# A change to a kernel

A Trainium2 kernel in raw Bass. Each change is traced through the code before it is run; then its result is given, and at the end why.

## The inputs

From the reference program:

~~~python
D_MODEL = 1024
BATCH = 1
SEQ = 512
DEPTH = 2
DEC_BATCH = 8
DEC_SEQ = 16
PAST_LEN = 256
CHUNK = 64
N_EVEN = (DEPTH + 1) // 2
N_ODD = DEPTH // 2
RMS_EPS = 1e-6
LN_EPS = 1e-5
CONF_DIM = 512
CONF_WIDTH = 31
SSD_HEADS = 8
SSD_HEAD_DIM = 64
SSD_DIM = SSD_HEADS * SSD_HEAD_DIM
SSD_STATE = 128
SSD_GROUPS = 2
SSD_CONV = 4
SSD_XBC = SSD_DIM + 2 * SSD_GROUPS * SSD_STATE
SSD_CHUNK = CHUNK
EV_PROJ = 2 * CONF_DIM + SSD_DIM + SSD_XBC + SSD_HEADS
EV_MIX = CONF_DIM + SSD_DIM
SC_DIM = 512
SC_WIDTH = 3
FOX_HEADS = 8
FOX_HEAD_DIM = 64
FOX_DIM = FOX_HEADS * FOX_HEAD_DIM
Q_BLOCK = 128
OD_PROJ = 3 * SC_DIM + 3 * FOX_DIM + FOX_HEADS
OD_MIX = SC_DIM + FOX_DIM
MEM_TOKENS = 256
MEM_HEADS = 4
MEM_HEAD_DIM = 128
MEM_DIM = MEM_HEADS * MEM_HEAD_DIM
FFN_DIM = -(-8 * D_MODEL // (3 * 256)) * 256
kernel_name = 'hybrid_stream_encoder_step'
~~~

The reference program's inputs, by name, type and shape:

~~~text
x_prompt: float32 [1, 512, 1024]
x_sample: float32 [8, 16, 1024]
state_conf_conv: float32 [1, 8, 30, 512]
state_ssd_conv: float32 [1, 8, 3, 1024]
state_ssd: float32 [1, 8, 8, 64, 128]
state_sconv: float32 [1, 8, 2, 512]
cache_fox_k: float32 [1, 8, 256, 8, 64]
cache_fox_v: float32 [1, 8, 256, 8, 64]
cache_fox_logf: float32 [1, 8, 256, 8]
cache_mem_k: float32 [2, 8, 256, 4, 128]
cache_mem_v: float32 [2, 8, 256, 4, 128]
mem_prompt: float32 [1, 256, 1024]
norm_mix_g: float32 [2, 1024]
norm_cross_g: float32 [2, 1024]
norm_mem_g: float32 [2, 1024]
norm_ffn_g: float32 [2, 1024]
ev_w_in: float32 [1, 1024, 2568]
ev_w_out: float32 [1, 1024, 1024]
conf_dw_w: float32 [1, 31, 512]
conf_dw_b: float32 [1, 512]
conf_ln_g: float32 [1, 512]
conf_ln_b: float32 [1, 512]
ssd_conv_w: float32 [1, 4, 1024]
ssd_conv_b: float32 [1, 1024]
ssd_dt_bias: float32 [1, 8]
ssd_a_log: float32 [1, 8]
ssd_d: float32 [1, 8]
ssd_norm_g: float32 [1, 512]
od_w_in: float32 [1, 1024, 3080]
od_w_out: float32 [1, 1024, 1024]
sconv_w: float32 [1, 3, 512]
fox_q_norm_g: float32 [1, 64]
fox_k_norm_g: float32 [1, 64]
fox_f_bias: float32 [1, 8]
xa_wq: float32 [2, 1024, 512]
xa_wk: float32 [2, 1024, 512]
xa_wv: float32 [2, 1024, 512]
xa_wo: float32 [2, 512, 1024]
xa_q_norm_g: float32 [2, 128]
xa_k_norm_g: float32 [2, 128]
ffn_w1: float32 [2, 1024, 2816]
ffn_w3: float32 [2, 1024, 2816]
ffn_w2: float32 [2, 2816, 1024]
~~~

## The kernel

This version passes the check below. Parts that the changes do not touch are left out, as marked.

~~~python
from contextlib import ExitStack
import numpy as np
import concourse.bass as bass
from concourse import mybir
F32 = mybir.dt.float32
F32R = mybir.dt.float32r
ALU = mybir.AluOpType
ACT = mybir.ActivationFunctionType
AX_X = mybir.AxisListType.X
P = 128
D = 1024
KD = D // P
SEQ, REQ, STEP = 512, 8, 16
NS = REQ * STEP
T = SEQ + NS
PAST = 256
HID = 2816
KH = HID // P
HALF = KH // 2
KS = 6
CONF, CW = 512, 31
XBC, XW = 1024, 4
SC, SW = 512, 3
NH = 8
HD = 64
MH, MT = 4, 256
CPROMPT, CREQ = CW - 1 + SEQ, CW - 1 + STEP
CONF_ROW = CPROMPT + REQ * CREQ
XPROMPT, XREQ = XW - 1 + SEQ, XW - 1 + STEP
XBC_ROW = XPROMPT + REQ * XREQ
SPROMPT, SREQ = SW - 1 + SEQ, SW - 1 + STEP
SC_ROW = SPROMPT + REQ * SREQ
NCH = T // P
NSEG = SEQ // P + REQ
KALL = PAST + STEP
NEG = -1e30
RING = 4
WCH = 2048
LAYERS = 2
CONST = {}
def _place(table, name, n):
    table[name] = (table.get("_", 0), n)
    table["_"] = table.get("_", 0) + n
for _n, _w in (("ident", P), ("ones", P), ("half", P), ("cmask", P), ("lmask", P), ("smask", P),
               ("d8", NH), ("nd8", NH), ("sel", 4 * P), ("nd16", P), ("req", REQ), ("negwin", 240), ("r16", P), ("m16", STEP)):
    _place(CONST, _n, _w)
PAR = {}
for _n, _w in (("mix0", KD), ("mix1", KD), ("cross0", KD), ("cross1", KD), ("mem0", KD), ("mem1", KD),
               ("ffn0", KD), ("ffn1", KD), ("cw", 4 * CW), ("cb", 4), ("lng", 4), ("lnb", 4),
               ("xw", KD * XW), ("xb", KD), ("gn", 4), ("sw", 4 * SW), ("fq", 1), ("fk", 1),
               ("xq0", 1), ("xq1", 1), ("xk0", 1), ("xk1", 1), ("dskip", 4),
               ("dtb", 1), ("alog", 1), ("fb", 1), ("wdt", KD * NH), ("wf", KD * NH)):
    _place(PAR, _n, _w)
SCAN_TILES = 5 * (NCH - 1) + 4 + REQ
TILE = {}
for _n, _c in (("glu", 8), ("mk0", 4), ("mv0", 2), ("mk1", 4), ("mv1", 2), ("xbc", 8), ("dt", 1), ("z", 4),
               ("tok", 2), ("scan", SCAN_TILES), ("evout", 8),
# ... lines 58 to 72 left out
def summed(m):
    return m + 1 + (4 if m >= 24 else 0)
CHUNKS, CHUNK, PIECE0 = [], {}, {"_": 0}
def _chunks(name, count, width, ends):
    CHUNK[name] = len(CHUNKS)
    CHUNKS.extend(("w_" + name, i, width, ends(i)) for i in range(count))
def _pairs(tile):
    return lambda i: TILE0[tile] + 2 * i + 2
def _cross_ffn(l):
    _chunks("q" + l, 2, WCH, _pairs("q" + l))
    _chunks("wo" + l, 4, 4 * 256, _pairs("wo" + l))
    for half in "ab":
        for name in ("up" + l + half, "down" + l + half):
            PIECE0[name] = PIECE0["_"]
            count, width = (HALF, WCH) if name[0] == "u" else (KD, HALF * P)
            PIECE0["_"] += 2 * count
            _chunks(name, count, width, lambda i: -(PIECE0[name] + 2 * i + 2))
# ... lines 90 to 103 left out
FOX_ITEMS = [(h, qt) for h in range(NH) for qt in range(4)]
NFOX = 4 * NH + REQ
NX = 10
SCALE_X = 128 ** -0.5
def build(nc, dram):
    ctx = ExitStack()
    with ctx:
        def sb(name, shape):
            return ctx.enter_context(nc.sbuf_tensor(name, shape, F32))
        def sem(name):
            return ctx.enter_context(nc.semaphore(name))
        const = sb("const", [P, CONST["_"]])
        par = sb("par", [P, PAR["_"]])
        def cst(name, rows=P):
            o, n = CONST[name]
            return const[0:rows, o:o + n]
        def pr(name, i=0, rows=P):
            o = PAR[name][0] + i
            return par[0:rows, o:o + 1]
# ... lines 123 to 136 left out
        ARENA = 24064
        with nc.sbuf_tensor("h", [P, KD, T], F32) as h:
            with nc.sbuf_tensor("arena", [P, ARENA], F32) as arena:
                pass
        hs = ctx.enter_context(nc.sbuf_tensor("h_split", [P, 2, KD, T], F32R))
        gs = ctx.enter_context(nc.sbuf_tensor("g_split", [P, 2, HALF, T], F32R))
        ws = ctx.enter_context(nc.sbuf_tensor("w_split", [P, 2, 2, KD * P], F32R))
        assert 2 * KD * T + 2 * HALF * T + 4 * KD * P <= KD * T + ARENA
        class Region:
            def __init__(self, at=0):
                self.at = at
            def __call__(self, *shape, rows=P):
                n = int(np.prod(shape))
                v = arena[0:rows, self.at:self.at + n]
                self.at += n
                assert self.at <= ARENA, self.at
                names = "abcd"[:len(shape)]
                if len(shape) > 1:
                    v = v.rearrange(f"p ({' '.join(names)}) -> p {' '.join(names)}",
                                    **{c: s for c, s in zip(names[1:], shape[1:])})
                return v
        r = Region()
        aglu = r(4, CONF_ROW)
        xbcp = r(KD, XBC_ROW)
        scan_room = r.at
        zs = r(4, T)
        memx = arena[:, scan_room:scan_room + KD * MT].rearrange("p (k m) -> p k m", k=KD)
        acc = r(4, T)
        xbcc = r(KD, T)
        xbcc_at = r.at - KD * T
        memh = arena[:, xbcc_at:xbcc_at + LAYERS * KD * MT].rearrange("p (l k m) -> p l k m", l=LAYERS, k=KD)
        hT = r(512)
        xdt = r(512)
# ... lines 170 to 176 left out
        ysc = r(4, P)
        assert r.at <= scan_room
        r = Region(scan_room + 4 * T)
        Pm = r(NH, P)
        Ee = r(4, P)
        assert r.at <= xbcc_at
        r = Region()
        cgu = r(4, SC_ROW)
        cacc = r(4, T)
        fqk = r(8, T)
        fv = r(NCH, 512)
        kc = r(2, 4, PAST)
        vc = r(2, 2, 512)
        qblk = r(2, 640)
        flog = r(REQ, KALL, rows=NH)
        fcr = r(REQ, KALL, rows=NH)
        fcp = r(SEQ, rows=NH)
        fl = r(T, rows=NH)
        fqd = r(2, NH, STEP, rows=NH)
        r = Region()
        xq = r(4, T)
        xo = r(4, T)
        xkc = r(4, 2, MH, MT)
        xvc = r(4, 2, 2, 512)
        xqb = r(REQ, 320)
        wf = work[:, :, :].rearrange("p a b -> p (a b)")
        fP = wf[:, 0:3 * 512].rearrange("p (b m) -> p b m", b=3)
        xP = wf[:, 0:3 * 512].rearrange("p (b s m) -> p b s m", b=3, s=2)
        fPT = xPT = wf[:, 3 * 512:5 * 512].rearrange("p (b k m) -> p b k m", b=2, k=4)
        assert 5 * 512 <= 4 * T
        G = [ctx.enter_context(nc.psum_tensor(f"G{i}", [P, 1024], F32)) for i in range(2)]
        S = ctx.enter_context(nc.psum_tensor("S", [P, 2, 512], F32))
        Q = ctx.enter_context(nc.psum_tensor("Q", [P, 2, 512], F32))
        QF = Q[:, :, :].rearrange("p a b -> p (a b)")
        HT = T // 2
        GF = [G[i][:, 512 - HT:512 + HT] for i in range(2)]
        high, split = sem("high"), sem("split")
        half_used = sem("half_used")
        h_raw, h_hi = sem("h_raw"), sem("h_hi")
        const_in, x_in, mem_in, pads_in = sem("const_in"), sem("x_in"), sem("mem_in"), sem("pads_in")
        chunk_in = [sem(f"chunk_in{i}") for i in range(RING)]
        tile_done = sem("tile_done")
        read = [sem(f"read{i}") for i in range(2)]
        S_done, Q_done = sem("S_done"), sem("Q_done")
        S_read = [sem(f"S_read{i}") for i in range(2)]
        Q_read = [sem(f"Q_read{i}") for i in range(2)]
        act_self, dve_self = sem("act_self"), sem("dve_self")
        sq_ready, sq_used = sem("sq_ready"), sem("sq_used")
        stat_read, rstd_ready = sem("stat_read"), sem("rstd_ready")
        applied = sem("applied")
        mk_applied, pool_self = sem("mk_applied"), sem("pool_self")
        small_ready, outs = sem("small_ready"), sem("outs")
        conv, xconv, xbc_done = sem("conv"), sem("xconv"), sem("xbc_done")
        mixed = sem("mixed")
        dt_abs, dt_log, cs_ready, de_ready = map(sem, ("dt_abs", "dt_log", "cs_ready", "de_ready"))
        state_in, xdte_ready, gated, hT_zero = map(sem, ("state_in", "xdte_ready", "gated", "hT_zero"))
        neg_ready, prob_ready, qblk_ready = map(sem, ("neg_ready", "prob_ready", "qblk_ready"))
        keys_in = [sem(f"keys_in{i}") for i in range(2)]
        values_in = [sem(f"values_in{i}") for i in range(2)]
        xcache_in = [sem(f"xcache_in{i}") for i in range(4)]
        sc_in, flog_in, f_abs, f_log, f_ready, fcum_ready, gbc = map(
            sem, ("sc_in", "flog_in", "f_abs", "f_log", "f_ready", "fcum_ready", "gbc"))
        block = ctx.enter_context(nc.Block())
        CONV_OUTS = 8 + 16
        SCAN_OUTS = CONV_OUTS + 2 + 2
        ODD_OUTS = SCAN_OUTS + 8 + 3
        def tile_wait(eng, n):
            eng.wait_ge(tile_done, n + 1)
        def read_wait(eng, n):
            eng.wait_ge(read[n % 2], n // 2 + 1)
        def padded(buf, j, pad, prompt, req, off):
            a = buf[:, j, off:off + SEQ]
            b = buf[:, j, prompt:prompt + REQ * req].rearrange("p (r t) -> p r t", r=REQ)
            return a, b[:, :, off:off + STEP]
        def raw_tile(k):
            return (tmp, sq)[k // 2 % 2][:, k % 2, :]
        def piece(name, u, s):
            up = name[0] == "u"
            w = ring[:, (CHUNK[name] + u) % RING, 0:WCH if up else HALF * P]\
                .rearrange("p (k n) -> p k n", k=KD if up else HALF)
            src = w[:, :, s * P:(s + 1) * P] if up else w[:, s * KS:HALF if s else KS]
            KT = src.shape[1]
            parts = [ws[:, s, part, 0:KT * P].rearrange("p (k n) -> p k n", k=KT) for part in range(2)]
            return src, parts[0], parts[1]
        def runs(ap):
            return ap.rearrange("p (r t) -> p r t", r=REQ)
        @block.sync
        def _(sp):
# ... lines 265 to 267 left out
            def load(c, idx, free):
                array, _, width, _ = CHUNKS[c]
                if free is not None:
                    done, count = free
                    sp.wait_ge(done, count)
                sp.dma_start(ring[:, c % RING, 0:width], dram[array][idx].rearrange("a p n -> (a p) n"))\
                    .then_inc(chunk_in[c % RING], 16)
            def slot_free(c):
                if c < RING:
                    return None
                count = CHUNKS[c - RING][3]
                return (tile_done, count) if count > 0 else (split, -count)
            c = 0
            while c < len(CHUNKS):
                name, idx = CHUNKS[c][0][2:], CHUNKS[c][1]
                if name in PIECE0:
                    count = HALF if name[0] == "u" else KD
                    for u in range(RING):
                        load(c + u, slice(u, u + 1), slot_free(c + u))
# ... lines 287 to 300 left out
            def store(dst, src):
                pool.dma_start(dst, src).then_inc(outs, 16)
                stores[0] += 1
            def stores_landed():
                pool.wait_ge(outs, 16 * stores[0])
# ... lines 306 to 346 left out
            def cross_caches(l, after):
                tile_wait(pool, after)
                for n in range(4):
                    pool.dma_start(xkc[:, n], dram["mem_k"][l, n]).then_inc(xcache_in[n], 16)
                    pool.dma_start(xvc[:, n], dram["mem_v"][l, n]).then_inc(xcache_in[n], 16)
# ... lines 352 to 357 left out
            def fox_keys(rq):
                if rq >= 2:
                    pool.wait_ge(S_done, 2 * NCH + NX + 4 * NH + rq - 1)
                pool.dma_start(kc[:, rq % 2], dram["fox_k"][rq]).then_inc(keys_in[rq % 2], 16)
            def fox_values(rq):
                if rq >= 2:
                    tile_wait(pool, TILE0["fo"] + 4 * NH + rq - 2)
                pool.dma_start(vc[:, rq % 2], dram["fox_v"][rq]).then_inc(values_in[rq % 2], 16)
# ... lines 366 to 395 left out
        def _(pe):
            nsq, nready, nstat = [0], [0], [0]
            nS, nQ = [0, 0], [0, 0]
            def mm(out, lhsT, rhs, start, stop, **kw):
                return nc.tensor.matmul(out, lhsT, rhs, start=start, stop=stop, **kw)
            def chunk(c):
                pe.wait_ge(chunk_in[c % RING], 16 * (c // RING + 1))
                return c % RING
            def begin(n, before=None):
                pe.wait_ge(read[n % 2], n // 2 if before is None else before)
                return G[n % 2]
            def project(n, wslot, col, KT, rhs, cols=256, width=T, normed=None):
                out = begin(n)
                wide = min(512, width)
                for k in range(KT):
                    if normed is not None:
                        pe.wait_ge(applied, normed + k)
                    w = ring[:, wslot, k * cols + col:k * cols + col + P]
                    first, last = k == 0, k == KT - 1
                    m = mm(out[:, 0:wide], w, rhs(k)[:, 0:wide], first, last)
                    if width > 512:
                        m = mm(out[:, 512:width], w, rhs(k)[:, 512:width], first, last)
                m.then_inc(tile_done, 1)
            def split_product(n, slot, p, KT, rhs, before=None, normed=None, start=0, stop=True):
                if start == 0:
                    begin(n, before)
                out = GF[n % 2]
                pe.wait_ge(split, p + 1)
                for k in range(KT):
                    if normed is not None:
                        pe.wait_ge(applied, normed + k)
                    for wpart, xpart in ((0, 0), (0, 1), (1, 0)):
                        w = ws[:, slot, wpart, k * P:(k + 1) * P]
                        for f in range(2):
                            fr = slice(f * HT, (f + 1) * HT)
                            m = mm(out[:, fr], w, rhs[:, xpart, start + k, fr],
                                   k == 0 and start == 0 and wpart + xpart == 0,
                                   stop and k == KT - 1 and wpart == 1)
                m.then_inc(tile_done if stop else half_used, 1)
            def rows(buf):
                return lambda k: buf[:, k, :]
# ... lines 437 to 451 left out
            def fill_S(b):
                pe.wait_ge(S_read[b], nS[b])
                nS[b] += 1
            def fill_Q(b):
                pe.wait_ge(Q_read[b], nQ[b])
                nQ[b] += 1
            pe.wait_ge(const_in, 32)
            ones, ident = cst("ones"), cst("ident")
            def projections(name, tiles, KT, rhs, cols=256, after=None, norm=None):
                normed = APPLIED[norm] - KD + 1 if norm else None
                for n in range(tiles):
                    if n % 2 == 0:
                        s = chunk(CHUNK[name] + n // 2)
                    project(TILE0[name] + n, s, n % 2 * P, KT, rhs, cols=cols, normed=None if n else normed)
                    if after:
                        after(n)
            def lagged_stat(n):
                if n:
                    stat(n - 1, KD, ones)
            def narrow(name, wname):
                out = begin(TILE0[name])
                o = PAR[wname][0]
                for k in range(KD):
                    w = par[:, o + k * NH:o + (k + 1) * NH]
                    mm(out[0:NH, 0:512], w, h[:, k, 0:512], k == 0, k == KD - 1)
                    m = mm(out[0:NH, 512:T], w, h[:, k, 512:T], k == 0, k == KD - 1)
                m.then_inc(tile_done, 1)
            def frame_major(n, lhs, sa, sc):
                out = begin(n)
                for k in range(KD):
                    mm(out[:, 0:256], lhs(k), ring[:, sa, k * 256:(k + 1) * 256], k == 0, k == KD - 1,
                       skip_group_check=True)
                    m = mm(out[:, 256:512], lhs(k), ring[:, sc, k * 256:(k + 1) * 256], False, k == KD - 1,
                           skip_group_check=True)
                m.then_inc(tile_done, 1)
# ... lines 487 to 594 left out
            def cross_and_ffn(l):
                stat(KD - 1, KD, ones)
                projections(f"q{l}", 4, KD, rows(h), norm=f"cross{l}", after=lambda n: n and stat(0, 1, ones))
                stat(0, 1, ones)
                pe.wait_ge(applied, APPLIED[f"q{l}.3"])
                pe.wait_ge(stat_read, nstat[0])
                def scores(it):
# ... lines 602 to 605 left out
                    for sl in range(2):
                        o = S[:, b, sl * MT:(sl + 1) * MT]
                        if it < 8:
                            qt, hh = it // 2, 2 * (it % 2) + sl
                            m = mm(o, xq[:, hh, qt * P:(qt + 1) * P], mkT[:, l, hh, :], True, True)
                            continue
                        pair = 2 * (it - 8) + sl
# ... lines 613 to 618 left out
                def transposes(it):
                    b = it % 2
                    fill_Q(b)
                    pe.wait_ge(prob_ready, (NX + NFOX) * l + it + 1)
                    for k in range(4):
                        m = nc.tensor.transpose(Q[:, b, k * P:(k + 1) * P],
                                                xP[:, it % 3, k // 2, k % 2 * P:(k % 2 + 1) * P], ident)
                    m.then_inc(Q_done, 1)
                def values(it):
# ... lines 628 to 630 left out
                    for sl in range(2):
# ... lines 632 to 638 left out
                        for e in range(2):
                            for hh in range(MH):
                                at = e * 64 + hh * STEP
                                for kh in range(2):
                                    m = mm(out[:, sl * P + at:sl * P + at + STEP],
                                           xvc[:, pair, e, kh, hh * P:(hh + 1) * P],
                                           xPT[:, b, 2 * sl + kh, at:at + STEP], kh == 0, kh == 1)
                    m.then_inc(tile_done, 1)
                for it in range(NX + 3):
# ... lines 648 to 654 left out
                read_wait(pe, TILE0[f"xo{l}"] + NX - 1)
                projections(f"wo{l}", 8, 4, rows(xo), after=lagged_stat)
                stat(KD - 1, KD, ones)
                for half in "ab":
                    t0, p0 = TILE0[f"up{l}{half}"], PIECE0[f"up{l}{half}"]
                    first = APPLIED[f"ffn{l}"] - KD + 1 if half == "a" else None
                    for j in range(2):
                        split_product(t0 + j, j, p0 + j, KD, hs, normed=first if j == 0 else None)
                    with pe.Fori(1, HALF) as i:
                        for j in range(2):
                            split_product(t0 + j, j, i * 2 + (p0 + j), KD, hs, before=i + (t0 + j) // 2)
                    t0, p0 = TILE0[f"down{l}{half}"], PIECE0[f"down{l}{half}"]
                    read_wait(pe, t0 - 1)
                    def down(j, i=0, before=None):
                        n, p = t0 + j, i * 4 + (p0 + 2 * j)
                        split_product(n, 0, p, KS, gs, before=before, stop=False)
                        split_product(n, 1, p + 1, HALF - KS, gs, start=KS)
                    if l == 0 and half == "b":
                        for j in range(KD):
                            down(j)
                            lagged_stat(j)
                        stat(KD - 1, KD, ones)
                    else:
                        with pe.Fori(0, KD // 2) as i:
                            for j in range(2):
                                down(j, i, before=i + (t0 + j) // 2)
            pe.wait_ge(mixed, 4)
            pe.wait_ge(applied, APPLIED["gn1"])
            projections("evout", 8, KD, rows(h), after=lagged_stat)
            cross_and_ffn(0)
            projections("cgu", 8, KD, rows(h), norm="mix1")
            narrow("f", "wf")
            projections("gb", 4, KD, rows(h))
            projections("fqk", 8, KD, rows(h), after=lambda n: n and stat(0, 1, cst("half")))
            stat(0, 1, cst("half"))
            sa, sc = chunk(CHUNK["fv"]), chunk(CHUNK["fv"] + 1)
            for c in range(NCH):
                frame_major(TILE0["fv"] + c, lambda k: h[:, k, c * P:(c + 1) * P], sa, sc)
            pe.wait_ge(applied, APPLIED["fqk.7"])
            read_wait(pe, TILE0["fv"] + NCH - 2)
            read_wait(pe, TILE0["fv"] + NCH - 1)
            pe.wait_ge(fcum_ready, 1)
            pe.wait_ge(stat_read, nstat[0])
            d8, nd8 = cst("d8", NH), cst("nd8", NH)
            nd16 = cst("nd16", NH)
            def fox_scores(it):
                b = it % 2
                fill_S(b)
                if it < 4 * NH:
                    hh, qt = FOX_ITEMS[it]
                    e, j, w = hh % 2, hh // 2, (qt + 1) * P
                    o, fr = S[:, b, 0:w], slice(qt * P, (qt + 1) * P)
                    mm(o, fqk[64 * e:64 * e + 64, j, fr], fqk[64 * e:64 * e + 64, 4 + j, 0:w], True, False,
                       skip_group_check=True)
                    mm(o, fcp[:, fr], d8[:, hh:hh + 1].broadcast_to([NH, w]), False, False,
                       skip_group_check=True)
                    mm(o, nd8[:, hh:hh + 1].broadcast_to([NH, P]), fcp[:, 0:w], False, False,
                       skip_group_check=True)
                    m = mm(S[:, b, qt * P:w], ident, cst("cmask"), False, True, skip_group_check=True)
                else:
                    rq = it - 4 * NH
                    old, new = S[:, b, 0:PAST], S[:, b, PAST:PAST + P]
                    pe.wait_ge(qblk_ready, 1 + rq + 1)
                    pe.wait_ge(keys_in[rq % 2], 16 * (rq // 2 + 1))
                    for j in range(4):
                        w = qblk[:, rq % 2, j * P:(j + 1) * P]
                        mm(old, w, kc[:, rq % 2, j, :], j == 0, False, skip_group_check=True)
                        mm(new, w, fqk[:, 4 + j, SEQ:T], False, False, skip_group_check=True)
                    mm(S[:, b, 0:384], fqd[:, rq % 2, :, :].rearrange("p a b -> p (a b)"),
                       ones[0:NH, 0:1].broadcast_to([NH, 384]), False, False, skip_group_check=True)
                    mm(old, nd16, fcr[:, rq, 0:PAST], False, False, skip_group_check=True)
                    mm(new, nd16, fcr[:, :, PAST:KALL], False, False, skip_group_check=True)
                    o = CONST["negwin"][0] + (REQ - 1 - rq) * STEP
                    mm(new, ones[0:1, :], const[0:1, o:o + P], False, False, skip_group_check=True)
                    m = mm(new[:, rq * STEP:(rq + 1) * STEP], cst("r16", STEP), cst("m16", STEP), False, True,
                           skip_group_check=True)
                m.then_inc(S_done, 1)
            def fox_tiles(it):
                return FOX_ITEMS[it][1] + 1 if it < 4 * NH else 3
            def fox_transposes(it):
                b = it % 2
                fill_Q(b)
                pe.wait_ge(prob_ready, NX + it + 1)
                for k in range(fox_tiles(it)):
                    m = nc.tensor.transpose(Q[:, b, k * P:(k + 1) * P], fP[:, it % 3, k * P:(k + 1) * P], ident)
                m.then_inc(Q_done, 1)
# ... lines 741 to 772 left out
        def _(act):
            nsq, nsum, nstat, nself = [0], [0], [0], [0]
            def A(*a, **k):
                return nc.scalar.activation(*a, **k)
            def own(ins):
                ins.then_inc(act_self, 1)
                nself[0] += 1
                act.wait_ge(act_self, nself[0])
            def square(src, width=T):
                if nsq[0] >= 2:
                    act.wait_ge(sq_used, summed(nsq[0] - 2))
                A(sq[:, nsq[0] % 2, 0:width], src, ACT.Square).then_inc(sq_ready, 1)
                nsq[0] += 1
            def sums(tiles):
                nsum[0] += tiles
                act.wait_ge(sq_used, nsum[0])
                m = nstat[0]
                if m >= 2:
                    by_pool, count = NORM[m - 2]
                    act.wait_ge(mk_applied if by_pool else applied, count)
                nstat[0] += 1
                return rstd[:, m % 2, :]
            def inv_std(tiles, scale, eps=0, width=T):
                r = sums(tiles)[:, 0:width]
                A(r, QF[:, 0:width], ACT.Ln, scale=scale, bias=small[:, eps:eps + 1]).then_inc(stat_read, 1)
                act.wait_ge(stat_read, nstat[0])
                A(r, r, ACT.Exp, scale=-0.5).then_inc(rstd_ready, 1)
            def evacuate(dst, n, func=ACT.Copy, width=T):
                tile_wait(act, n)
                A(dst, G[n % 2][:, 0:width], func).then_inc(read[n % 2], 1)
            def head_norms(dst, n0, tiles, scale, width=T):
                for j in range(tiles):
                    evacuate(dst(j), n0 + j, width=width)
                    read_wait(act, n0 + j)
                    square(dst(j), width)
                    if j:
                        inv_std(1, scale, width=width)
                inv_std(1, scale, width=width)
            def high_part(name, u, s, done, count, i=0):
                c = CHUNK[name] + u
                if s == 0:
                    act.wait_ge(chunk_in[c % RING], i * 16 + 16 * (c // RING + 1))
                act.wait_ge(done, count)
                src, hi, _ = piece(name, u, s)
                A(hi, src, ACT.Copy).then_inc(high, 1)
            def residual_squares(name, after=None):
                for j in range(KD):
                    read_wait(act, TILE0[name] + j)
                    square(x[:, j, :])
                    if after:
                        after(j)
                inv_std(KD, 1.0 / D)
# ... lines 825 to 830 left out
            for j in range(4):
                if j >= 2:
                    read_wait(act, t0 + 2 * (j - 2) + 1)
                evacuate(tmp[:, j % 2, :], t0 + 2 * j, ACT.Sigmoid)
                if j == 0:
# ... lines 836 to 904 left out
                def exps(it):
                    b, i = it % 2, first + it
                    act.wait_ge(neg_ready, i + 1)
                    act.wait_ge(Q_done, 2 * NCH + i - 2)
                    for sl in range(2):
                        m = A(xP[:, it % 3, sl, :], S[:, b, sl * MT:(sl + 1) * MT], ACT.Exp, scale=SCALE_X,
                              bias=stats[:, b, 2 + sl:3 + sl], accum_out=stats[:, b, 4 + sl:5 + sl])
                    m.then_inc(S_read[b], 1)
                def turned(it):
                    b, i = it % 2, first + it
                    act.wait_ge(Q_done, 2 * NCH + i + 1)
                    if it >= 2:
                        tile_wait(act, TILE0[f"xo{l}"] + it - 2)
                    A(xPT[:, b, :, :].rearrange("p a b -> p (a b)"), Q[:, b, :], ACT.Copy)\
                        .then_inc(Q_read[b], 1)
# ... lines 920 to 929 left out
                def gate(j, n, step=0):
                    act.wait_ge(read[(n + 1) % 2], step * RING + (n - 3) // 2 + 1)
                    act.wait_ge(tile_done, step * (2 * RING) + n + 1)
                    A(tmp[:, j % 2, :], GF[n % 2], ACT.Silu).then_inc(read[n % 2], 1)
# ... lines 934 to 936 left out
                    def tiles(u, i=0):
                        for s in range(2):
                            n = t0 + 2 * u + s
                            if s == 0:
                                gate(u, n, i)
                            nxt = (up, u + 1) if u < HALF - 1 else (down, 0)
                            high_part(*nxt, s, tile_done, i * (2 * RING) + n + 1, i)
# ... lines 944 to 960 left out
            for j in range(4):
                if j >= 2:
                    read_wait(act, t0 + 2 * (j - 2) + 1)
                evacuate(tmp[:, j % 2, :], t0 + 2 * j)
            act.wait_ge(f_abs, 1)
# ... lines 966 to 970 left out
            def fox_width(it):
                return (FOX_ITEMS[it][1] + 1) * P if it < 4 * NH else 384
            def fox_exps(it):
                b, i, w = it % 2, NX + it, fox_width(it)
                act.wait_ge(neg_ready, i + 1)
                act.wait_ge(Q_done, 2 * NCH + i - 2)
                A(fP[:, it % 3, 0:w], S[:, b, 0:w], ACT.Exp, bias=stats[:, b, 2:3],
                  accum_out=stats[:, b, 4:5]).then_inc(S_read[b], 1)
            def fox_turned(it):
                b, i, w = it % 2, NX + it, fox_width(it)
                act.wait_ge(Q_done, 2 * NCH + i + 1)
                if it >= 2:
                    tile_wait(act, TILE0["fo"] + it - 2)
                A(fPT[:, b, :, :].rearrange("p a b -> p (a b)")[:, 0:w], Q[:, b, 0:w], ACT.Copy)\
                    .then_inc(Q_read[b], 1)
# ... lines 986 to 993 left out
        def _(dve):
            v = nc.vector
            nself, nnorm = [0], [0]
            def own(ins):
                ins.then_inc(dve_self, 1)
                nself[0] += 1
                dve.wait_ge(dve_self, nself[0])
            def norm(pairs, gain, width=T):
                m = nnorm[0]
                dve.wait_ge(rstd_ready, m + 1)
                for j, (dst, src) in enumerate(pairs):
                    v.scalar_tensor_tensor(out=dst, in0=src, scalar=gain(j), in1=rstd[:, m % 2, 0:width],
                                           op0=ALU.mult, op1=ALU.mult).then_inc(applied, 1)
                nnorm[0] += 1
            def norm_x(name):
                norm([(h[:, k, :], x[:, k, :]) for k in range(KD)], lambda k: pr(name, k))
            def add_residual(name, after=None):
                for j in range(KD):
                    n = TILE0[name] + j
                    tile_wait(dve, n)
                    v.tensor_tensor(x[:, j, :], x[:, j, :], G[n % 2][:, 0:T], ALU.add)\
                        .then_inc(read[n % 2], 1)
                    if after:
                        after(j)
            def low_part(name, u, s, i=0):
                dve.wait_ge(high, i * (2 * RING) + (PIECE0[name] + 2 * u + s + 1))
                src, hi, lo = piece(name, u, s)
                v.tensor_tensor(lo, src, hi.bitcast(F32), ALU.subtract).then_inc(split, 1)
# ... lines 1022 to 1064 left out
            for j in range(KD):
# ... lines 1066 to 1069 left out
                for w in range(XW):
                    for i in range(2):
# ... lines 1072 to 1074 left out
                        else:
                            dve.wait_ge(xconv, done - 1)
                            ins = v.scalar_tensor_tensor(out=out[i], in0=src, scalar=pr("xw", j * XW + w),
                                                         in1=out[i], op0=ALU.mult, op1=ALU.add)
                        ins.then_inc(xconv, 1)
                        done += 1
            n = TILE0["dt"]
# ... lines 1082 to 1102 left out
            for at, w, s0, ns in ((0, P, 0, 4), (SEQ, STEP, 4, REQ)):
                seg = lambda row: dtb[:, row, at:at + w * ns].rearrange("p (s t) -> p s t", s=ns)
                ins = v.tensor_tensor(seg(2), seg(3), csend[:, s0:s0 + ns].unsqueeze(2).broadcast_to([NH, ns, w]),
                                      ALU.subtract)
            ins.then_inc(cs_ready, 1)
            m = nnorm[0]
            dve.wait_ge(rstd_ready, m + 1)
# ... lines 1110 to 1123 left out
            for c in range(NCH):
# ... lines 1125 to 1142 left out
                for gr in range(2):
                    dve.wait_ge(S_read[gr], c + 1)
                    ins = v.tensor_tensor(Pm[:, 4 * gr:4 * gr + 4, :], Lm[:, 4 * gr:4 * gr + 4, :],
                                          Q[:, 0, gr * P:(gr + 1) * P].unsqueeze(1).broadcast_to([P, 4, P]),
                                          ALU.mult)
                ins.then_inc(Q_read[0], 1)
                tile_wait(dve, n + 3)
                dve.wait_ge(Q_read[1], c + 1)
# ... lines 1151 to 1171 left out
                own(ins)
                v.tensor_tensor(h[:, 4:8, fr], h[:, 4:8, fr], zs[:, :, fr], ALU.mult).then_inc(gated, 1)
                n += 5
            dve.wait_ge(gated, NCH)
            for gr in range(2):
                norm([(h[:, 4 + 2 * gr + k, :],) * 2 for k in range(2)], lambda k: pr("gn", 2 * gr + k))
            def cross_and_ffn(l):
# ... lines 1179 to 1184 left out
                for hh in range(MH):
                    ins = v.tensor_copy(xqb[:, :, hh * 80:hh * 80 + STEP], runs(xq[:, hh, SEQ:T]))
                ins.then_inc(qblk_ready, 1)
                first = (NX + NFOX) * l
                def maxima(it):
                    b, i = it % 2, first + it
                    dve.wait_ge(S_done, 2 * NCH + i + 1)
                    own(v.tensor_reduce(stats[:, b, 0:2], S[:, b, :].rearrange("p (s m) -> p s m", s=2),
                                        AX_X, ALU.max))
                    v.tensor_scalar(stats[:, b, 2:4], stats[:, b, 0:2], -SCALE_X, None, ALU.mult)\
                        .then_inc(neg_ready, 1)
                def normalise(it):
                    b, i = it % 2, first + it
                    dve.wait_ge(S_read[b], NCH + i // 2 + 1)
                    own(v.reciprocal(stats[:, b, 6:8], stats[:, b, 4:6]))
                    v.tensor_tensor(xP[:, it % 3, :, :], xP[:, it % 3, :, :],
                                    stats[:, b, 6:8].unsqueeze(2).broadcast_to([P, 2, MT]), ALU.mult)\
                        .then_inc(prob_ready, 1)
                def results(it):
# ... lines 1204 to 1210 left out
                    else:
                        for sl in range(2):
                            at = SEQ + (2 * (it - 8) + sl) * 2 * STEP
                            for e in range(2):
                                src = o[:, sl * P + e * 64:sl * P + e * 64 + 64]
                                ins = v.tensor_copy(xo[:, :, at + e * STEP:at + (e + 1) * STEP],
                                                    src.rearrange("p (h t) -> p h t", h=MH))
                    ins.then_inc(read[n % 2], 1)
                for it in range(NX + 3):
                    if it < NX:
# ... lines 1221 to 1240 left out
                def gated_tile(j, n, step=0):
                    at = bass.ds(step * (RING * T) + j * T, T)
                    raw, hi, lo = tmp[:, j % 2, :], gf[:, 0, at], gf[:, 1, at]
                    own = step * (2 * RING) + (nself[0] + 2 * j)
                    dve.wait_ge(read[n % 2], step * RING + n // 2 + 1)
                    dve.wait_ge(tile_done, step * (2 * RING) + n + 2)
                    v.tensor_tensor(raw, raw, GF[(n + 1) % 2], ALU.mult).then_inc(dve_self, 1)
                    dve.wait_ge(dve_self, own + 1)
                    v.tensor_copy(hi, raw).then_inc(dve_self, 1)
                    dve.wait_ge(dve_self, own + 2)
                    v.tensor_tensor(lo, raw, hi.bitcast(F32), ALU.subtract).then_inc(read[(n + 1) % 2], 1)
                for half in "ab":
                    up, down = f"up{l}{half}", f"down{l}{half}"
                    t0 = TILE0[up]
                    def tiles(u, i=0):
                        nxt = (up, u + 1) if u < HALF - 1 else (down, 0)
                        low_part(*nxt, 0, i)
                        gated_tile(u, t0 + 2 * u, i)
                        low_part(*nxt, 1, i)
                    with dve.Fori(0, HALF // RING) as i:
                        for u in range(RING):
                            tiles(u, i)
                    for u in range(HALF // RING * RING, HALF):
                        tiles(u)
                    nself[0] += 2 * HALF
                    for j in range(KD):
                        n = TILE0[down] + j
# ... lines 1268 to 1299 left out
            for w in range(SW):
                for i in range(8):
# ... lines 1302 to 1304 left out
                    if w == 0:
                        ins = v.tensor_scalar(out, src, pr("sw", j * SW), None, ALU.mult)
                    else:
                        dve.wait_ge(gbc, done - 7)
                        ins = v.scalar_tensor_tensor(out=out, in0=src, scalar=pr("sw", j * SW + w), in1=out,
                                                     op0=ALU.mult, op1=ALU.add)
                    ins.then_inc(gbc, 1)
                    done += 1
            dve.wait_ge(f_log, 1)
            v.scalar_tensor_tensor(out=fl, in0=tmp[0:NH, 0, :], scalar=0.0, in1=tmp[0:NH, 1, :],
                                   op0=ALU.min, op1=ALU.subtract).then_inc(f_ready, 1)
            dve.wait_ge(f_ready, 1)
            dve.wait_ge(flog_in, 16)
            own(v.tensor_copy(flog[:, :, PAST:KALL], runs(fl[:, SEQ:T])))
            v.tensor_tensor_scan(out=fcp, data0=one.broadcast_to([NH, SEQ]), data1=fl[:, 0:SEQ], initial=0.0,
                                 op0=ALU.mult, op1=ALU.add)
            for rq in range(REQ):
                ins = v.tensor_tensor_scan(out=fcr[:, rq, :], data0=one.broadcast_to([NH, KALL]), data1=flog[:, rq, :],
                                           initial=0.0, op0=ALU.mult, op1=ALU.add)
            ins.then_inc(fcum_ready, 1)
            v.memset(qblk, 0.0)
            dve.wait_ge(gbc, done)
            for j in range(4):
                n = TILE0["gb"] + j
                tile_wait(dve, n)
                v.tensor_tensor(cacc[:, j, :], cacc[:, j, :], G[n % 2][:, 0:T], ALU.mult).then_inc(read[n % 2], 1)
            for j in range(8):
                norm([(fqk[:, j, :],) * 2], lambda _: small[:, 4:5] if j < 4 else pr("fk"))
            dve.wait_ge(applied, APPLIED["fqk.7"])
            dve.wait_ge(fcum_ready, 1)
            def fox_queries(rq):
                b = rq % 2
                if rq >= 2:
                    dve.wait_ge(S_done, 2 * NCH + NX + 4 * NH + rq - 1)
                for e in range(2):
                    half = slice(64 * e, 64 * e + 64)
                    v.tensor_copy(qblk[half, b, :].rearrange("p (j s) -> p j s", s=160)
                                  [:, :, STEP * e:STEP * (e + 1)],
                                  fqk[half, 0:4, SEQ + rq * STEP:SEQ + (rq + 1) * STEP])
                v.tensor_tensor(fqd[:, b, :, :], cst("d8", NH).unsqueeze(2).broadcast_to([NH, NH, STEP]),
                                fcr[:, rq, PAST:KALL].unsqueeze(1).broadcast_to([NH, NH, STEP]), ALU.mult)\
                    .then_inc(qblk_ready, 1)
            def fox_width(it):
                return (FOX_ITEMS[it][1] + 1) * P if it < 4 * NH else 384
            def fox_maxima(it):
                b, i = it % 2, NX + it
                dve.wait_ge(S_done, 2 * NCH + i + 1)
                own(v.tensor_reduce(stats[:, b, 0:1], S[:, b, 0:fox_width(it)], AX_X, ALU.max))
                v.tensor_scalar(stats[:, b, 2:3], stats[:, b, 0:1], -1.0, None, ALU.mult).then_inc(neg_ready, 1)
            def fox_normalise(it):
                b, i, w = it % 2, NX + it, fox_width(it)
                dve.wait_ge(S_read[b], NCH + i // 2 + 1)
                own(v.reciprocal(stats[:, b, 6:7], stats[:, b, 4:5]))
                v.tensor_scalar(fP[:, it % 3, 0:w], fP[:, it % 3, 0:w], stats[:, b, 6:7], None, ALU.mult)\
                    .then_inc(prob_ready, 1)
            def fox_results(it):
                n = TILE0["fo"] + it
                tile_wait(dve, n)
                if it < 4 * NH:
                    hh, qt = FOX_ITEMS[it]
                    half = slice(64 * (hh % 2), 64 * (hh % 2) + 64)
                    ins = v.tensor_copy(h[half, 4 + hh // 2, qt * P:(qt + 1) * P], G[n % 2][half, 0:P])
                else:
                    at = SEQ + (it - 4 * NH) * STEP
                    for e in range(2):
                        half = slice(64 * e, 64 * e + 64)
                        ins = v.tensor_copy(h[half, 4:8, at:at + STEP],
                                            G[n % 2][half, 0:P].rearrange("p (j c) -> p j c", j=4)
                                            [:, :, STEP * e:STEP * (e + 1)])
                ins.then_inc(read[n % 2], 1)
            for it in range(NFOX + 3):
                if 0 <= it + 1 - 4 * NH < REQ:
                    fox_queries(it + 1 - 4 * NH)
                if it < NFOX:
                    fox_maxima(it)
                if 1 <= it <= NFOX:
                    fox_normalise(it - 1)
                if it >= 3:
                    fox_results(it - 3)
            add_residual("odout")
            cross_and_ffn(1)
def _feature_major(a):
    return a.T.reshape(-1, P, a.shape[0]).transpose(1, 0, 2)
def _cols(a):
    return a.reshape(-1, P).T
def _weights(w, width=256):
    K, N = w.shape
    return w.reshape(K // P, P, N // width, width).transpose(2, 1, 0, 3).reshape(N // width, P, -1)
def _paired(a, b):
    K = a.shape[0]
    return np.stack([a.reshape(K, -1, P), b.reshape(K, -1, P)], axis=2).reshape(K, -1)
def _constants():
    c = np.zeros((P, CONST["_"]), np.float32)
    def put(name, a):
        o = CONST[name][0]
        c[0:a.shape[0], o:o + a.shape[1]] = a
    i, j = np.arange(P)[:, None], np.arange(P)[None, :]
    eight = np.arange(NH)
    put("ident", i == j)
    put("ones", np.ones((P, P)))
    put("half", i // HD == j // HD)
    put("cmask", np.where(j <= i, 0.0, NEG))
    put("lmask", np.where(i <= j, 0.0, NEG))
    put("smask", np.where((i <= j) & (i // STEP == j // STEP), 0.0, NEG))
    put("d8", eight[:, None] == eight)
    put("nd8", np.where(eight[:, None] == eight, -1.0, 0.0))
    put("req", i // STEP == np.arange(REQ))
    put("negwin", np.where(np.arange(240) // STEP == REQ - 1, 0.0, NEG)[None, :])
    put("r16", i[:STEP] == j % STEP)
    put("m16", np.where(j[:, :STEP] <= i[:STEP], 0.0, NEG))
    put("sel", eight[:, None] == np.repeat(eight, HD))
    put("nd16", np.where(eight[:, None] == np.repeat(eight, STEP), -1.0, 0.0))
    return c
def kernel(**inputs):
    import concourse.bacc as bacc
    from concourse.bass_utils import run_bass_kernel_spmd
    a = {k: np.asarray(v) for k, v in inputs.items()}
    f32 = np.float32
    par = np.zeros((P, PAR["_"]), f32)
    def put(name, m):
        o = PAR[name][0]
        par[0:m.shape[0], o:o + m.shape[1]] = m
# ... lines 1427 to 1442 left out
    put("fq", np.tile(a["fox_q_norm_g"][0], 2)[:, None])
    put("fk", np.tile(a["fox_k_norm_g"][0], 2)[:, None])
    put("dskip", _cols(np.repeat(a["ssd_d"][0], HD)))
    put("dtb", a["ssd_dt_bias"][0][:, None])
    put("alog", a["ssd_a_log"][0][:, None])
# ... lines 1448 to 1451 left out
    arrays = {
        "par": par,
        "const": _constants(),
        "x": _feature_major(np.concatenate([a["x_prompt"][0], a["x_sample"].reshape(NS, D)])),
        "mem": _feature_major(a["mem_prompt"][0]),
        "conf_state": a["state_conf_conv"][0].reshape(REQ, CW - 1, 4, P).transpose(3, 2, 0, 1),
# ... lines 1458 to 1497 left out
    dram = {k[3:]: nc.dram_tensor(k, v.shape, F32, kind="ExternalInput").ap() for k, v in arrays.items()}
    for k, s in out_shapes.items():
        dram[k] = nc.dram_tensor(k, s, F32, kind="ExternalOutput").ap()
# ... lines 1501 to 1509 left out
    return tuple(np.ascontiguousarray(v) for v in (
        y[:SEQ].reshape(1, SEQ, D), y[SEQ:].reshape(REQ, STEP, D),
        prompt_state(r["o_conf_p"]), run_state(r["o_conf_s"]),
        prompt_state(r["o_xbc_p"]), run_state(r["o_xbc_s"]),
        r["o_ssd_p"].T.reshape(1, 1, NH, HD, P),
        r["o_ssd_s"].transpose(1, 2, 0).reshape(1, REQ, NH, HD, P),
# ... lines 1516 to 1523 left out
~~~

## The check

Each version is built for the chip and then run in the instruction-level simulator with its race detector on. The run must end, and the outputs must be finite and agree with the reference within bounds. A version can fail by a data race, a semaphore race, a deadlock, NaN or inf, wrong values, a read of memory that it has not written, or a refusal by the build. The simulator fills memory that was never written with NaN and refuses most reads of bytes that still belong to an earlier tile.

## Change 1, to the kernel above

~~~diff
--- before.py
+++ after.py
@@ -42,7 +42,7 @@
     table[name] = (table.get("_", 0), n)
     table["_"] = table.get("_", 0) + n
 for _n, _w in (("ident", P), ("ones", P), ("half", P), ("cmask", P), ("lmask", P), ("smask", P),
-               ("d8", NH), ("nd8", NH), ("sel", 4 * P), ("nd16", P), ("req", REQ), ("negwin", 240), ("r16", P), ("m16", STEP)):
+               ("d8", NH), ("sel", 4 * P), ("nd16", P), ("req", REQ), ("negwin", 240), ("r16", P), ("m16", STEP)):
     _place(CONST, _n, _w)
 PAR = {}
 for _n, _w in (("mix0", KD), ("mix1", KD), ("cross0", KD), ("cross1", KD), ("mem0", KD), ("mem1", KD),
@@ -188,7 +188,11 @@
         kc = r(2, 4, PAST)
         vc = r(2, 2, 512)
         qblk = r(2, 640)
+        flog_at = r.at
         flog = r(REQ, KALL, rows=NH)
+        BR = 32 + NH
+        fdif = arena[:, flog_at:flog_at + 4 * SEQ].rearrange("p (b f s) -> p b f s", b=2, f=2)
+        assert 4 * SEQ <= REQ * KALL
         fcr = r(REQ, KALL, rows=NH)
         fcp = r(SEQ, rows=NH)
         fl = r(T, rows=NH)
@@ -230,6 +234,7 @@
         mixed = sem("mixed")
         dt_abs, dt_log, cs_ready, de_ready = map(sem, ("dt_abs", "dt_log", "cs_ready", "de_ready"))
         state_in, xdte_ready, gated, hT_zero = map(sem, ("state_in", "xdte_ready", "gated", "hT_zero"))
+        fdif_ready = sem("fdif_ready")
         neg_ready, prob_ready, qblk_ready = map(sem, ("neg_ready", "prob_ready", "qblk_ready"))
         keys_in = [sem(f"keys_in{i}") for i in range(2)]
         values_in = [sem(f"values_in{i}") for i in range(2)]
@@ -664,10 +669,11 @@
                         for j in range(2):
                             split_product(t0 + j, j, i * 2 + (p0 + j), KD, hs, before=i + (t0 + j) // 2)
                     t0, p0 = TILE0[f"down{l}{half}"], PIECE0[f"down{l}{half}"]
-                    read_wait(pe, t0 - 1)
+                    read_wait(pe, t0 - 2 * HALF + 2 * KS - 1)
                     def down(j, i=0, before=None):
                         n, p = t0 + j, i * 4 + (p0 + 2 * j)
                         split_product(n, 0, p, KS, gs, before=before, stop=False)
+                        read_wait(pe, t0 - 1)
                         split_product(n, 1, p + 1, HALF - KS, gs, start=KS)
                     if l == 0 and half == "b":
                         for j in range(KD):
@@ -695,7 +701,6 @@
             read_wait(pe, TILE0["fv"] + NCH - 1)
             pe.wait_ge(fcum_ready, 1)
             pe.wait_ge(stat_read, nstat[0])
-            d8, nd8 = cst("d8", NH), cst("nd8", NH)
             nd16 = cst("nd16", NH)
             def fox_scores(it):
                 b = it % 2
@@ -706,10 +711,9 @@
                     o, fr = S[:, b, 0:w], slice(qt * P, (qt + 1) * P)
                     mm(o, fqk[64 * e:64 * e + 64, j, fr], fqk[64 * e:64 * e + 64, 4 + j, 0:w], True, False,
                        skip_group_check=True)
-                    mm(o, fcp[:, fr], d8[:, hh:hh + 1].broadcast_to([NH, w]), False, False,
-                       skip_group_check=True)
-                    mm(o, nd8[:, hh:hh + 1].broadcast_to([NH, P]), fcp[:, 0:w], False, False,
-                       skip_group_check=True)
+                    if qt == 0:
+                        pe.wait_ge(fdif_ready, hh + 1)
+                    mm(o, fdif[:, hh % 2, 0, fr], fdif[:, hh % 2, 1, 0:w], False, False, skip_group_check=True)
                     m = mm(S[:, b, qt * P:w], ident, cst("cmask"), False, True, skip_group_check=True)
                 else:
                     rq = it - 4 * NH
@@ -1321,7 +1325,14 @@
             for rq in range(REQ):
                 ins = v.tensor_tensor_scan(out=fcr[:, rq, :], data0=one.broadcast_to([NH, KALL]), data1=flog[:, rq, :],
                                            initial=0.0, op0=ALU.mult, op1=ALU.add)
-            ins.then_inc(fcum_ready, 1)
+            own(ins)
+            own(v.memset(fdif, 0.0))
+            v.memset(fdif[32:BR, :, 0, :], -1.0)
+            v.memset(fdif[0:NH, :, 1, :], 1.0).then_inc(fcum_ready, 1)
+            def head_factors(hh):
+                one_hot = cst("d8", NH)[:, hh:hh + 1]
+                v.tensor_scalar(fdif[0:NH, hh % 2, 0, :], fcp, one_hot, None, ALU.mult)
+                v.tensor_scalar(fdif[32:BR, hh % 2, 1, :], fcp, one_hot, None, ALU.mult).then_inc(fdif_ready, 1)
             v.memset(qblk, 0.0)
             dve.wait_ge(gbc, done)
             for j in range(4):
@@ -1332,6 +1343,8 @@
                 norm([(fqk[:, j, :],) * 2], lambda _: small[:, 4:5] if j < 4 else pr("fk"))
             dve.wait_ge(applied, APPLIED["fqk.7"])
             dve.wait_ge(fcum_ready, 1)
+            for hh in range(2):
+                head_factors(hh)
             def fox_queries(rq):
                 b = rq % 2
                 if rq >= 2:
@@ -1377,6 +1390,8 @@
                     fox_queries(it + 1 - 4 * NH)
                 if it < NFOX:
                     fox_maxima(it)
+                if it < 4 * NH and it % 4 == 0 and 2 <= it // 4 + 1 < NH:
+                    head_factors(it // 4 + 1)
                 if 1 <= it <= NFOX:
                     fox_normalise(it - 1)
                 if it >= 3:
@@ -1407,7 +1422,6 @@
     put("lmask", np.where(i <= j, 0.0, NEG))
     put("smask", np.where((i <= j) & (i // STEP == j // STEP), 0.0, NEG))
     put("d8", eight[:, None] == eight)
-    put("nd8", np.where(eight[:, None] == eight, -1.0, 0.0))
     put("req", i // STEP == np.arange(REQ))
     put("negwin", np.where(np.arange(240) // STEP == REQ - 1, 0.0, NEG)[None, :])
     put("r16", i[:STEP] == j % STEP)
~~~

### Trace

1. Hunks in order.
- H1: drops `nd8` from CONST; later offsets move down by 8.
- H2: adds `fdif`, a [128, 2, 2, 512] view of `arena` at `flog_at` over `flog`; `BR` = 40.
- H3: new semaphore `fdif_ready`.
- H4: PE's wait before the down projections is lowered; `read_wait(pe, t0 - 1)` moves between the two `split_product` calls.
- H5: drops local names `d8`, `nd8` on PE.
- H6: two K=8 matmuls become one K=128 matmul on `fdif`, behind `fdif_ready`.
- H7: DVE waits on the last scan, three memsets on `fdif`, `fcum_ready` moves to the last memset; `head_factors` defined.
- H8: `head_factors(0)`, `(1)` before the loop.
- H9: `head_factors(it // 4 + 1)` after `fox_maxima(it)` when `it % 4 == 0`.
- H10: drops the host `put("nd8")`.

2. H1, H5, H10. Does anything still use `nd8` or PE's `d8`? The printed uses were the two removed matmuls. DVE uses `cst("d8", NH)`, which stays. Offsets come from `CONST[...]` on both host and device, so they move together. `fox_values` and parts of `kernel`, `cross_and_ffn`, `results`, `scores`, `stat`, `values` are left out and are not guessed at.

3. H4, numbers. HALF = 11, KS = 6. Up tiles are t0u .. t0u+21; the old wait `t0 - 1` is t0u+21, the tile whose read `gated_tile(10, ...)` posts, so down's t0 = t0u+22. New wait: t0u+22−22+12−1 = t0u+11. `gated_tile(u, t0u+2u)` ends with the `lo` write `.then_inc(read[(n + 1) % 2], 1)`; for u = 5 that is tile t0u+11. `hi` was completed before through `dve_self`. First product: KT = 6, start = 0, reads `gs[:, :, 0..5]`. Rows 0..5 are written by u = 0..5, each posting on the same parity semaphore in DVE order. The count for tile t0u+11 covers all six.

4. H4, PSUM. `begin(n)` for down tile t0 waits `read[n % 2] >= n // 2`, which is tile t0−2 = t0u+20 read by ACT's `gate`. In the Fori, `before = i + (t0 + j) // 2` gives the same for i = 0. The second product reads rows 6..10 after `read_wait(pe, t0 - 1)`, a constant that later trips meet at once. Can the gap deadlock? `gated_tile(10)` needs `tile_done` for t0u+21, already posted, and piece (down, 0, s=0) comes before it on DVE, s=1 after. PE needs nothing later. Tile t0 writes G[t0%2] while DVE reads the other G tensor. Closed by `begin` and the moved wait.

5. H2, space. 2048 ≤ 8·272 = 2176, so `fdif` lies within `flog`'s columns and does not touch `fcr`. It now spans all 128 partitions of those columns. Partitions 8..127 there held earlier regions (xbcc, xvc, `gs`/`ws` aliases). `flog_at` = 4·(514+144) + 2560 + 5120 + 2560 + 2048 + 2048 + 1280 = 18248. `hs`+`gs` take 10240+14080 = 24320 words from the start of `h`, i.e. up to arena column 19200; `ws` follows. The memset comes after `f_log`, downstream of `narrow("f")`, which PE issues after layer 0's down matmuls; matmuls complete in program order per the Trainium skill, "TensorE: Matmul & The Clock Gate". ACT's last `ws` write precedes its `f_log` work and was consumed through `high`. Next users in layer 1 (`xvc`, columns 5120+8192 = 13312 up to 21504) load after `tile_wait(pool, after)`, which already had to cover `fcr` reads by the later decode items.

6. H7, neighbours on DVE. Scans read `flog`; `own(ins)` on the last scan precedes the zero memset over the same bytes. `own(v.memset(fdif, 0.0))` precedes the two partial memsets, which write disjoint partitions and disjoint f. Start partitions 0 and 32 are quadrant starts. `fcum_ready` fires after all scans, so PE's `fcr` reads stay covered. `dve.wait_ge(fcum_ready, 1)` precedes `head_factors`, and `own(ins)` also covers the `fcp` scan. Every byte of `fdif` is written under the name `arena` before PE reads it.

7. H7, operands. The second `tensor_scalar` reads `fcp` and `one_hot` on partitions 0..7 and writes 32..39. One tensor input, pointer scalar in the same quadrant as it; the Trainium skill, "VectorE: DVE Perf Modes", models a separate output start quadrant, and the same-start check it names is on inputs. Eight channels shifted by a whole quadrant. A small refusal risk remains.

8. H6, values. lhsT = `fdif[:, s, 0, fr]`: rows 0..7 hold onehot·fcp[q], rows 32..39 hold −1, others 0. rhs = `fdif[:, s, 1, 0:w]`: rows 0..7 hold 1, rows 32..39 hold onehot·fcp[k]. Sum = fcp[hh,q] − fcp[hh,k], as the two old matmuls gave. Shapes K=128, M=128, N=w ≤ 512, fp32. Zero rows multiply zeros, no NaN.

9. H6, read after write. PE waits `fdif_ready >= hh + 1` at qt = 0. DVE posts in order: heads 0, 1 (count 2), then it = 4 → head 2, 8 → 3, ..., 24 → 7; it = 28 gives 8, excluded. Total 8. The increment sits on the second `tensor_scalar`, after the first in the DVE's FIFO. One incrementing engine, so each count has one meaning.

10. H9, write after read. `head_factors(2)` at it = 4 overwrites slot 0, last read by item 3 (head 0, qt 3). It follows `fox_maxima(4)`, which waits `S_done >= 2*NCH + NX + 4 + 1`, i.e. items 0..4 done. Item 3's matmul precedes that increment in PE order. Slot 1 is in use by items 4..7 and is untouched. Middle: it = 12, head 4, slot 0, last read by item 11; wait covers item 12. Last: it = 24, head 7, slot 1, last read by head 5, item 23; covered. Earlier DVE writes of the same slot were completed through the `own` waits between.

11. Deadlock. PE's item 8 needs head 2, posted after `fox_maxima(4)`, needing only item 4. Item 28 needs head 7, posted after item 24. PE's scores cannot lead by more than two items (`fill_S`), so each factor arrives without a cycle.

12. Row tiles. The first matmul uses 64 rows at partition 64·e; the new one uses all 128 rows, as does the `cmask` matmul in the same group. For e = 1 the old neighbours were rows 64..127 and rows 0..7; the new neighbour overlaps the rows of the first matmul rather than sitting in a disjoint row tile, which lowers the exposure. The `start` flag stays on the first matmul only.

13. Weighing. No certain fault appears. The riskiest new access is the overwrite of slot `hh % 2` in `head_factors`, closed by `dve.wait_ge(S_done, 2 * NCH + i + 1)` in `fox_maxima`. Residual risks: the quadrant-shifted write refused by the build, and the race detector on the 128-partition memset over aliased bytes. The forecast is a pass.

Verdict before the run: it passes the check (chance of passing: 72 in 100).

### Result

The version passed the check.

## Why change 1 passed

A near version failed with a data race:

~~~text
PsumBankConflict: PSUM bank conflict (core 0): PE WRITE(S) and the earlier PE WRITE(S) both use PSUM bank 4, partitions 0-31, and nothing orders them: the earlier instruction is PE instruction #4876 and engine PE is only synchronized with PE instructions through #4869. PSUM collision: two Tensor Engine matmuls from different row tiles (stationary operands at SBUF partitions 64 and 0, tiling mode 64x128) write the same PSUM bank quadrant (partitions 0-127 and 0-127) without ordering. The PE array runs different row tiles of one tiling mode concurrently; on trn2 this is NRT error 1004 (PSUM_COLLISION) at 4 or more fp32 columns per matmul and silently wrong sums at 1-2 columns.
[cut]
~~~

From that version to this one:

~~~diff
--- before.py
+++ after.py
@@ -43,5 +43,5 @@
     table["_"] = table.get("_", 0) + n
 for _n, _w in (("ident", P), ("ones", P), ("half", P), ("cmask", P), ("lmask", P), ("smask", P),
-               ("d8", NH), ("nd8", NH), ("sel", 4 * P), ("nd16", P), ("req", REQ), ("negwin", 240), ("r16", P), ("m16", STEP)):
+               ("d8", NH), ("sel", 4 * P), ("nd16", P), ("req", REQ), ("negwin", 240), ("r16", P), ("m16", STEP)):
     _place(CONST, _n, _w)
 PAR = {}
@@ -192,5 +192,5 @@
         flog = r(REQ, KALL, rows=NH)
         BR = 32 + NH
-        fdif = arena[0:BR, flog_at:flog_at + 4 * SEQ].rearrange("p (b f s) -> p b f s", b=2, f=2)
+        fdif = arena[:, flog_at:flog_at + 4 * SEQ].rearrange("p (b f s) -> p b f s", b=2, f=2)
         assert 4 * SEQ <= REQ * KALL
         fcr = r(REQ, KALL, rows=NH)
@@ -1423,5 +1423,4 @@
     put("smask", np.where((i <= j) & (i // STEP == j // STEP), 0.0, NEG))
     put("d8", eight[:, None] == eight)
-    put("nd8", np.where(eight[:, None] == eight, -1.0, 0.0))
     put("req", i // STEP == np.arange(REQ))
     put("negwin", np.where(np.arange(240) // STEP == REQ - 1, 0.0, NEG)[None, :])
~~~

The most exposed place is the new bias matmul in `fox_scores`, `mm(o, fdif[:, hh % 2, 0, fr], fdif[:, hh % 2, 1, 0:w], ...)`. It writes the same bank of `S` as the score matmul just before it, with no completion wait between them. For odd heads that score matmul takes its stationary operand from `fqk[64 * e:64 * e + 64, ...]` at partition 64, a 64-row tile.

The deciding rule is in the message and in the Trainium skill, "PSUM — Partial Sum Buffer": two TensorE writes from different row tiles of one tiling mode into one bank and quadrant collide.

The near version declared `fdif = arena[0:BR, ...]` with `BR` = 40. Forty rows from partition 0 likely ran in the 64x128 mode that the message names, so operands at partitions 64 and 0 match this pair, likely first at head 1. Here `fdif = arena[:, ...]` gives 128 rows, the whole array, so there is no second 64-row tile. `own(v.memset(fdif, 0.0))` zeroes partitions 8 to 31 and 40 to 127, so the extra rows add nothing and carry no NaN.

The original 8-row matmuls likely escaped by falling in another tiling mode. The simulator's pass settles nothing about the chip: not run.

The trace in hindsight. Step 12 decided it, but only as "lowers the exposure". The rule is same tiling mode with different row tiles, and 128 rows remove that pair. Step 13 ranked the slot overwrite above it.

Step 5 rested partly on left-out lines (the callers of `cross_caches`, ACT's `ws` writes before `f_log`). Step 3 inferred the down `t0` from the old wait, since the tile table is left out. Step 12 left open why the old 8-row neighbours were safe.

The result settles step 7's doubt (the build accepts the write to partitions 32 to 39) and the doubt over the 128-partition memset on aliased bytes, in the simulator only.

To carry over. When a change alters the row count or start partition of a matmul's stationary operand, list its neighbours that write the same PSUM bank with no wait, and check whether two now share a tiling mode on different row tiles. If the operand is widened to 128 rows, check that the added partitions are zeroed before the first read.
